# A change to a kernel

A Trainium2 kernel in raw Bass. Each change is traced through the code before it is run; then its result is given, and at the end why.

## The inputs

From the reference program:

~~~python
D_MODEL = 1024
BATCH = 1
SEQ = 512
DEPTH = 2
DEC_BATCH = 8
DEC_SEQ = 8
PAST_LEN = 512
PAGE_SIZE = 128
HEAD_DIM = 64
ML_HEADS = 4
RW_HEADS = 4
NSA_HEADS = 8
NSA_KV_HEADS = 2
NSA_GROUP = NSA_HEADS // NSA_KV_HEADS
ML_WIDTH = ML_HEADS * HEAD_DIM
RW_WIDTH = RW_HEADS * HEAD_DIM
NSA_WIDTH = NSA_HEADS * HEAD_DIM
KV_WIDTH = NSA_KV_HEADS * HEAD_DIM
MIX_WIDTH = ML_WIDTH + RW_WIDTH + NSA_WIDTH
ML_CHUNK = 64
ML_CONV = 4
ML_NORM_EPS = 1e-6
RW_LORA_W = 64
RW_LORA_A = 64
RW_LORA_G = 128
RW_GN_EPS = 64e-5
CMP_LEN = 32
CMP_STRIDE = 16
CMP_HID = 128
SEL_BLOCK = 64
SEL_TOPN = 8
WINDOW = 512
Q_BLOCK = 64
ROPE_THETA = 10000.0
D_FF = 2816
N_EXPERTS = 8
TOP_K = 2
D_EXP = 1408
RMS_EPS = 1e-6
NEG = -1e30
SEL_NEG = -1e9
FORCE_BONUS = 1e3
ML_COLS = 4 * ML_WIDTH + 2 * ML_HEADS
RW_COLS = 3 * RW_WIDTH + RW_LORA_W + RW_LORA_A + RW_LORA_G
NSA_COLS = NSA_WIDTH + 6 * KV_WIDTH + 3 * NSA_HEADS
N_IN = ML_COLS + RW_COLS + NSA_COLS
~~~

The reference program's inputs, by name, type and shape:

~~~text
x_prompt: float32 [1, 512, 1024]
x_sample: float32 [8, 8, 1024]
cache_nsa_kv: float32 [2, 40, 128, 4, 2, 64]
cache_win_kv: float32 [2, 8, 512, 2, 2, 64]
state_mlstm_C: float32 [2, 8, 4, 64, 64]
state_mlstm_n: float32 [2, 8, 4, 64]
state_mlstm_m: float32 [2, 8, 4]
state_mlstm_conv: float32 [2, 8, 3, 512]
state_rwkv_S: float32 [2, 8, 4, 64, 64]
state_rwkv_shift: float32 [2, 8, 1024]
page_table: int32 [8, 4]
norm_mix_w: float32 [2, 1024]
w_in: float32 [2, 1024, 3360]
ml_conv_w: float32 [2, 4, 512]
ml_conv_b: float32 [2, 512]
ml_b_i: float32 [2, 4]
ml_b_f: float32 [2, 4]
ml_norm_w: float32 [2, 256]
rw_mu: float32 [2, 1024]
rw_w0: float32 [2, 256]
rw_w2: float32 [2, 64, 256]
rw_a0: float32 [2, 256]
rw_a2: float32 [2, 64, 256]
rw_g2: float32 [2, 128, 256]
rw_k_k: float32 [2, 256]
rw_k_a: float32 [2, 256]
rw_r_k: float32 [2, 4, 64]
rw_ln_w: float32 [2, 256]
rw_ln_b: float32 [2, 256]
nsa_cmp_pos: float32 [2, 2, 32, 64]
nsa_cmp_w1: float32 [2, 2, 2048, 128]
nsa_cmp_w2: float32 [2, 2, 128, 64]
w_out: float32 [2, 1024, 1024]
norm_ffn_w: float32 [2, 1024]
ffn_w1: float32 [1, 1024, 2816]
ffn_w3: float32 [1, 1024, 2816]
ffn_w2: float32 [1, 2816, 1024]
moe_router: float32 [1, 1024, 8]
moe_w1: float32 [1, 8, 1024, 1408]
moe_w3: float32 [1, 8, 1024, 1408]
moe_w2: float32 [1, 8, 1408, 1024]
norm_final_w: float32 [1024]
~~~

## The kernel

This version passes the check below. Parts that the changes do not touch are left out, as marked.

~~~python
from contextlib import ExitStack
import numpy as np
import concourse.bass as bass
from concourse import mybir
F32 = mybir.dt.float32
F32R = mybir.dt.float32r
I32 = mybir.dt.int32
ALU = mybir.AluOpType
ACT = mybir.ActivationFunctionType
AX = mybir.AxisListType
P = 128
D = 1024
# ... lines 13 to 21 left out
DEPTH = 2
PAST = 512
PAGES = PAST // P
HD = 64
CMP = 31
STRIDE = 16
CLEN = 32
# ... lines 29 to 31 left out
SCALE = HD ** -0.5
# ... lines 33 to 38 left out
for _name, _w in (("nmix", 8), ("nffn", 8), ("convw", 16), ("convb", 4), ("mu", 8), ("w0", 2), ("a0", 2),
                  ("kk", 2), ("ka", 2), ("rk", 2), ("lnw", 2), ("lnb", 2), ("mlw", 2), ("gb", 1), ("flag", 1),
                  ("cpos", 32)):
    _v[_name] = _n
    _n += _w
NV = _n
VEC = dict(_v)
def tables():
# ... lines 47 to 50 left out
    c["onesbd"] = (i[:, None] // HD == i[None, :] // HD) * 1.0
    rot = np.zeros((P, P))
    for o in (0, HD):
        for d in range(HD // 2):
            rot[o + d + HD // 2, o + d] = -1.0
            rot[o + d, o + d + HD // 2] = 1.0
    c["rot"] = rot
    pos = np.concatenate([np.arange(SEQ), np.tile(PAST + np.arange(TS), NB)]).astype(np.float32)
    half = HD // 2
    inv = (np.float32(10000.0) ** (-np.arange(half, dtype=np.float32) / np.float32(half))).astype(np.float32)
# ... lines 61 to 80 left out
    c["bd65"] = np.tile((i[:, None] // HD == b65[None, :]) * 1.0, (1, 2))
# ... lines 82 to 84 left out
    cm = (np.arange(CMP) * STRIDE + CLEN - 1)[None, None, :] <= (np.arange(PT)[None, :, None] * P + i[:, None, None])
# ... lines 86 to 95 left out
    cs, ss = np.arange(CMP) * STRIDE, np.arange(NBLK) * HD
    ov = np.clip(np.minimum(cs[:, None] + CLEN, ss[None, :] + HD) - np.maximum(cs[:, None], ss[None, :]), 0, None)
# ... lines 98 to 101 left out
    for j in range(2):
        s = np.zeros((4, P))
        s[2 * j, :HD] = 1.0
        s[2 * j + 1, HD:] = 1.0
# ... lines 106 to 111 left out
def table_layout():
    at, col = {}, 0
    for k, v in tables().items():
        at[k] = (col, v.shape[0], v.shape[1])
        col += v.shape[1]
    return at, col
# ... lines 118 to 130 left out
class Space:
    def __init__(self, buf, start, end):
        self.buf, self.at, self.end = buf, start, end
    def take(self, *dims):
        n = int(np.prod(dims))
        assert self.at + n <= self.end, (self.at, n, self.end)
        v = self.buf[:, self.at:self.at + n]
        self.at += n
        if len(dims) == 2:
            v = v.rearrange("p (a b) -> p a b", b=dims[1])
        elif len(dims) == 3:
            v = v.rearrange("p (a b c) -> p a b c", b=dims[1], c=dims[2])
        elif len(dims) == 4:
            v = v.rearrange("p (a b c d) -> p a b c d", b=dims[1], c=dims[2], d=dims[3])
        return v
def build(nc, A):
    with ExitStack() as ctx:
# ... lines 148 to 152 left out
        def S(name):
            if name not in sems:
                part = name.startswith(FIRST)
                if part or name.startswith(SECOND):
                    if used[part] == len(shared):
                        shared.append(ctx.enter_context(nc.semaphore(f"part_{len(shared)}")))
                    sems[name] = shared[used[part]]
                    used[part] += 1
                else:
                    sems[name] = ctx.enter_context(nc.semaphore(name))
            return sems[name]
        def sb(name, cols):
            return ctx.enter_context(nc.sbuf_tensor(name, [P, cols], F32))
        ARENA = 21000
        place, at_ = {}, 2560 // 4
        for name, n_ in (("tab", TAB_W), ("x", KD * T), ("n", KD * T), ("cols", NCH * T), ("small", 1400),
                         ("h", 5 * 2 * 256), ("arena", ARENA), ("page", NB * PAGES)):
            place[name] = at_
            at_ += -(-n_ // 8) * 8
        def put_at(name, n_, at, dt=F32, rows=P):
            return nc.alloc_sbuf_tensor_at(name, [rows, n_], dt, offset=4 * at)
# ... lines 174 to 178 left out
        h_buf = put_at("h_buf", 5 * 2 * 256, place["h"])
        arena = put_at("arena", ARENA, place["arena"])
        page_buf = put_at("page_buf", NB * PAGES, place["page"], I32, 1)
# ... lines 182 to 184 left out
        xl_buf = put_at("xl_buf", KD * T, place["arena"] + XL_AT, F32R)
        whl_buf = put_at("whl_buf", 6 * UNIT, place["arena"] + 3 * UNIT, F32R)
# ... lines 187 to 189 left out
        ps_buf = ctx.enter_context(nc.psum_tensor("ps_buf", [P, 8, 512], F32))
# ... lines 191 to 201 left out
        HB = h_buf[:, :].rearrange("p (m i c) -> p m i c", m=2, i=5)
        sm = Space(small, 0, 1400)
        vec = sm.take(NV)
# ... lines 205 to 208 left out
        n64 = sm.take(40)
        n64b = sm.take(40)
        decb = sm.take(2, 12)
        posb = sm.take(4)
# ... lines 213 to 230 left out
        assert sm.at <= 1400
        def V(name, k=0, lo=0, hi=P):
            c = VEC[name] + k
            return vec[lo:hi, c:c + 1]
        def bank(i, n=512, rows=P):
            return ps_buf[0:rows, i, 0:n]
        sync = nc.sync
        hsp = Space(h_buf, 0, 2560)
# ... lines 239 to 242 left out
        sp1 = Space(arena, 3 * UNIT + 2 * 2 * KD * P, XL_AT)
# ... lines 244 to 249 left out
        sp2 = Space(arena, 0, ARENA)
# ... lines 251 to 263 left out
        den = sp2.take(8)
        sp3 = Space(arena, 0, ARENA)
        rw_w = sp3.take(2, 256)
        ra = sp3.take(2, T)
# ... lines 268 to 273 stand in the diff
        nbt = sp3.take(2, T)
        kht = sp3.take(2, T)
        e3 = sp3.take(2, T)
        tk_flat = sp3.take(5 * 3 * 256)
        TK = tk_flat.rearrange("p (i c) -> p i c", i=5)
        XU = sp3.take(2, 256)
        S0 = sp3.take(256)
        mid = sp3.take(2, 4)
# ... lines 282 to 285 left out
        Dt = [cols_buf[:, c + 2560:c + 3072] for c in RW_AT]
        S0s = sp3.take(2, NB, P)
        rmask = sp3.take(NB, 64)
        Yb = [sp3.take(512), cols_buf[:, RW_AT[1] + 3072:RW_AT[1] + 3584]]
# ... lines 290 to 301 stand in the diff
        cvt = sp4.take(8, 2, HD)
        cvbd = sp4.take(2, 4 * HD)
        cw2 = sp4.take(2, HD)
        qrs = sp4.take(2, NB * 32)
        svt = sp4.take(5, P)
        wvt = sp4.take(5, P)
        osamp = sp4.take(2, P)
# ... lines 309 to 315 stand in the diff
        svq = [sp5.take(4, PAGES, P), lo_c.take(4, PAGES, P)]
        wvq = [sp5.take(4, 4, P), after_cmp.take(4, 4, P)]
        Sb = sp5.take(3, T)
        PTb = sp5.take(3, 5, P)
        obr = sp5.take(8, HD)
        oacc = sp5.take(4, 4, P)
        Cb = oacc[:, 0, 0, :].rearrange("p (m k) -> p m k", m=4)
        PTc = oacc[:, 1, :, :]
        qrot = Space(cols_buf, 0, 4 * T).take(4, T)
        sp6 = Space(arena, 9 * UNIT, XL_AT)
# ... lines 326 to 332 left out
        htmp = Space(cols_buf, 2 * FC * T, NCH * T).take(2, T)
        def raw(slot, nk):
            return arena[:, slot * UNIT:slot * UNIT + nk * P]
# ... lines 336 to 340 left out
        def split_lo(g, slot, rslot, nk, size, *sig):
            g(nc.gpsimd.tensor_tensor(part(slot, 1, nk, size), raw(rslot, nk), part(slot, 0, nk, size).bitcast(F32),
                                      ALU.subtract), *sig)
# ... lines 344 to 352 left out
        def unit_products(slot, nk, size, xh, xl, b, before=None):
# ... lines 354 to 367 left out
        def norm_act(a, tag, rs, final=False):
# ... lines 369 to 374 left out
            a(ac.activation(rs, rs, ACT.Sqrt), S(tag + "_root"))
# ... lines 376 to 384 left out
        def norm_dve(v, tag, rs, w, final=False):
# ... lines 386 to 389 left out
            v(ve.reciprocal(rs, rs))
            for k in range(KD + 1):
# ... lines 392 to 395 left out
                if k and not final:
                    ve.wait_ge(S(tag + "_hi"), k)
                    v(ve.tensor_tensor(XL[:, k - 1, :], ntmp[:, (k - 1) % 3, :], XH[:, k - 1, :].bitcast(F32), ALU.subtract),
# ... lines 399 to 423 left out
        def proj_act(a):
            for c in range(2):
                proj_hi(a, c)
            for c in range(NCH):
# ... lines 428 to 433 left out
                if c < 4 or 8 <= c < 16:
                    pad, k, h = (qkpad, c, 3) if c < 4 else (rwpad, c - 8, 1)
                    a(nc.scalar.copy(pad[:, k, h:h + HALF], bank(b, HALF)))
                    a(nc.scalar.copy(pad[:, k, h + HALF:h + SEQ], bank(b + 1, rest)))
                    a(nc.scalar.copy(pad_s(pad, k, h, h), s64), S("proj_out"))
                elif c == CGATE:
                    a(nc.scalar.activation(halves(cols[:, c, :]), two(b), ACT.Identity, bias=V("gb")), S("proj_out"))
# ... lines 441 to 445 left out
            for c in range(4):
                a(nc.scalar.activation(cols[:, c, :], cols[:, c, :], ACT.Silu))
                if c >= 2:
                    a(nc.scalar.mul(cols[:, c, :], cols[:, c, :], SCALE))
        def proj_dve(v):
# ... lines 451 to 472 left out
            for c in range(8):
                ve.wait_ge(S("proj_out"), 8 + c + 1)
                for y, pad in both(8 + c):
                    n = SEQ if pad is pad_p else TS
                    now = pad(rwpad, c, 1, 1, n)
                    v(ve.tensor_tensor(y, pad(rwpad, c, 1, 0, n), now, ALU.subtract))
# ... lines 479 to 482 left out
        def onehot(h, n):
            return ident[0:4, h:h + 1].to_broadcast([4, n])
# ... lines 485 to 487 left out
        def rows_dve(v):
# ... lines 489 to 503 left out
            v(ve.scalar_tensor_tensor(r(RL), r(RF), 0.0, r(RL), ALU.min, ALU.subtract))
# ... lines 505 to 511 left out
            v(ve.tensor_copy(til(RP, P, SEQ), R[0:4, RM, P - 1:SEQ - P:P].unsqueeze(2).to_broadcast([4, PT - 1, P])))
            v(ve.tensor_copy(seg(RP), m0_in[0:4, :].unsqueeze(2).to_broadcast([4, NB, TS])))
            v(ve.tensor_tensor(r(RU), r(RB), r(RM), ALU.subtract))
            v(ve.tensor_tensor(r(RI), r(RU), r(RP), ALU.add))
            v(ve.tensor_tensor(G[0:4, :], ig, r(RB), ALU.subtract))
# ... lines 517 to 520 left out
            v(ve.tensor_tensor(til(RT), G[0:4, 0:SEQ].rearrange("p (c t) -> p c t", t=P),
                               seg12[0:4, 0, 0:4].unsqueeze(2).to_broadcast([4, 4, P]), ALU.add))
            v(ve.tensor_tensor(seg(RT), G[0:4, SEQ:T].rearrange("p (b t) -> p b t", t=TS),
                               seg12[0:4, 0, 4:12].unsqueeze(2).to_broadcast([4, NB, TS]), ALU.add), S("exp_args"))
# ... lines 525 to 539 left out
        def ml_pe():
# ... lines 541 to 554 left out
            for i, (t0, n) in enumerate(TILES):
# ... lines 556 to 562 left out
                last.then_inc(S("ml_logd"), 1)
                for h in range(4):
                    j, f = h // 2, h % 2
                    last = pe.matmul(ps_buf[0:n, 1 + f, j * n:j * n + n], cols[64 * f:64 * f + 64, CK + j, t0:t0 + n],
                                     cols[64 * f:64 * f + 64, CQ + j, t0:t0 + n], start=True, stop=True)
# ... lines 568 to 573 stand in the diff
                    o = ps_buf[0:n, 3, j * 130:j * 130 + 130]
                    if i < 4:
                        pe.matmul(o, qs[:, j, t0:t0 + n], Cp[:, j * 130:j * 130 + 130], start=True, stop=False)
                    else:
                        pe.wait_ge(S("ml_qmask"), j + 1)
# ... lines 579 to 581 left out
                    if j == 0:
                        pe.wait_ge(S("ml_S"), i + 1)
# ... lines 584 to 593 left out
                else:
                    for j in range(2):
                        pe.wait_ge(S("ml_vm"), j + 1)
                        for g in range(3):
                            nb = min(3, NB - 3 * g)
# ... lines 599 to 606 stand in the diff
                ac.wait_ge(S("ml_logd"), i + 1)
                ac.wait_ge(S("ml_kv_out"), 5)
                for h in range(4):
                    idx = (h % 2) * 2 + h // 2
                    a(ac.activation(DT[0:n, idx * n:idx * n + n], ps_buf[0:n, 0, h * n:h * n + n], ACT.Exp,
# ... lines 612 to 618 stand in the diff
            v(ve.memset(v1, 1.0))
            v(ve.memset(h_buf[:, :], 0.0), S("ml_state"))
            ve.wait_ge(S("ml_cols"), 1)
            v(ve.tensor_copy(GT[:, 0:4, :], bank(0).rearrange("p (i c) -> p i c", c=P)))
            v(ve.tensor_copy(GT[0:64, 4, :], ps_buf[0:64, 1, 0:P]))
# ... lines 624 to 628 left out
            for i, (t0, n) in enumerate(TILES):
                ve.wait_ge(S("ml_kv"), i + 1)
                v(ve.tensor_tensor(wk[0:n, i, :].rearrange("p (h d) -> p h d", h=4),
                                   ps_buf[0:n, 7, 0:256].rearrange("p (h d) -> p h d", h=4),
                                   GT[0:n, i, 32:36].unsqueeze(2).to_broadcast([n, 4, HD]), ALU.mult))
                v(ve.tensor_copy(v1[0:n, i, :].rearrange("p (h d) -> p h d", h=4)[:, :, 0:HD],
                                 ps_buf[0:n, 7, 256:512].rearrange("p (h d) -> p h d", h=4)), S("ml_kv_out"))
            for i, (t0, n) in enumerate(TILES):
                if i == 4:
                    v(ve.tensor_tensor(qmask, qs[:, 0, SEQ:T].unsqueeze(1).to_broadcast([P, NB, NS_TOK]),
# ... lines 639 to 641 left out
                for f in range(2):
                    v(ve.tensor_tensor(STb[0:n, 2 * f * n:2 * f * n + 2 * n], ps_buf[0:n, 1 + f, 0:2 * n],
                                       DT[0:n, 2 * f * n:2 * f * n + 2 * n], ALU.mult), *([S("ml_S")] if f else []))
                if i == 4:
                    ve.wait_ge(S("ml_qmask_used"), 1)
                    v(ve.tensor_tensor(qmask, qs[:, 1, SEQ:T].unsqueeze(1).to_broadcast([P, NB, NS_TOK]),
# ... lines 648 to 650 left out
                v(ve.tensor_copy(den[0:n, 4:8], num[:, :, HD]))
                v(ve.scalar_tensor_tensor(den[0:n, 0:4], den[0:n, 4:8], -1.0, den[0:n, 4:8], ALU.mult, ALU.max))
                v(ve.tensor_tensor(den[0:n, 0:4], den[0:n, 0:4], GT[0:n, i, 64:68], ALU.max))
                v(ve.reciprocal(den[0:n, 4:8], den[0:n, 0:4]))
                v(ve.tensor_tensor(HB[0:n, 0, i, :].rearrange("p (h d) -> p h d", h=4), num[:, :, 0:HD],
                                   den[0:n, 4:8].unsqueeze(2).to_broadcast([n, 4, HD]), ALU.mult))
                if i < 4:
# ... lines 658 to 662 left out
                    v(ve.tensor_tensor(Cp, Cp, tb("bd65"), ALU.mult), S("ml_state"), S("ml_h"))
                else:
                    for j in range(2):
                        v(ve.tensor_tensor(vm[0:64], v1[0:64, 4, 130 * j:130 * j + 130].unsqueeze(1).to_broadcast([64, NB, 130]),
                                           tb("segsb", 64).unsqueeze(2).to_broadcast([64, NB, 130]), ALU.mult), S("ml_vm"))
                        ve.wait_ge(S("ml_add"), 5 + j)
                        v(ve.tensor_tensor(Cs[:, j], Cs[:, j], decb[:, j, 4:12].unsqueeze(2).to_broadcast([P, NB, 130]), ALU.mult))
# ... lines 670 to 707 left out
        def rwprep_act(a):
# ... lines 709 to 712 left out
            for j in range(2):
                a(ac.activation(halves(e3[:, j, :]), two(2 * j), ACT.Sqrt))
            ac.sem_inc(S("rw_kk_len"), 1)
            ac.wait_ge(S("rw_w_pre"), 1)
            for j in range(2):
                a(ac.activation(halves(rcumx[:, j, :]), two(4 + 2 * j), ACT.Sigmoid, bias=V("w0", j)),
                  *([S("rw_decay")] if j else []))
            ac.wait_ge(S("rw_a_pre"), 1)
            for j in range(2):
                a(ac.activation(halves(ra[:, j, :]), two(2 * j), ACT.Sigmoid, bias=V("a0", j)),
# ... lines 723 to 735 left out
        def rwprep_dve(v):
# ... lines 737 to 740 left out
            v(ve.tensor_scalar(omka, vec[:, VEC["ka"]:VEC["ka"] + 2], -1.0, 1.0, ALU.mult, ALU.add))
            ve.wait_ge(S("rw_kk_len"), 1)
            v(ve.tensor_scalar(e3, e3, 1e-12, None, ALU.max))
            v(ve.reciprocal(e3, e3))
# ... lines 745 to 756 left out
            v(ve.tensor_tensor(rcumx, rcum, kht, ALU.subtract))
            for j in range(2):
                v(ve.tensor_copy(mid[:, j, :], rcum[:, j, P // 2 - 1:SEQ:P]))
            for buf in (rcum, rcumx):
                for j in range(2):
                    w = buf[:, j, 0:SEQ].rearrange("p (c t) -> p c t", t=P)
                    v(ve.tensor_tensor(w, w, mid[:, j, :].unsqueeze(2).to_broadcast([P, PT, P]), ALU.subtract))
# ... lines 764 to 769 left out
            for j in range(2):
                for dst, a0, b0 in krv(j, 0):
                    n = min(P, b0 - a0)
                    v(ve.tensor_tensor(dst, nbt[:, j, a0:b0].rearrange("p (i t) -> p i t", t=n),
                                       rcumx[:, j, a0:b0].rearrange("p (i t) -> p i t", t=n), ALU.mult))
# ... lines 775 to 779 left out
            for j in range(2):
                for dst, a0, b0 in krv(j, 1):
                    n = min(P, b0 - a0)
                    v(ve.tensor_tensor(dst, cols[:, CR + j, a0:b0].rearrange("p (i t) -> p i t", t=n),
                                       rcum[:, j, a0:b0].rearrange("p (i t) -> p i t", t=n), ALU.mult))
# ... lines 785 to 796 left out
        def rw_pe():
            pe = nc.tensor
            rounds = [0, 0]
            for group in RW_GROUPS:
                for s_, i in enumerate(group):
                    t0, n = TILES[i]
                    if s_:
                        pe.wait_ge(S("rw_tile" if group[0] else "rw_rows_out"), group[0] or len(TILES))
# ... lines 805 to 811 left out
                for s_, i in enumerate(group):
# ... lines 813 to 817 left out
                n, L = TILES[group[0]][1], levels(group[0])
                for k in range(1, L):
                    for s_ in range(len(group)):
# ... lines 821 to 826 left out
                    for s_ in range(len(group)):
                        pe.wait_ge(S(f"rw_Y_out_{s_}"), rounds[s_])
                        for b, l_, r_ in ((1, Dt, Yb), (2, Yb, Dt)):
                            if b == 2 or k < L - 1:
                                for q in range(4):
                                    c = slice(q * n, q * n + n)
                                    last = pe.matmul(ps_buf[0:n, 4 * s_ + b, c], l_[s_][0:n, c], r_[s_][0:n, c],
                                                     start=True, stop=True)
                        last.then_inc(S(f"rw_DD_{s_}"), 1)
                for s_, i in enumerate(group):
# ... lines 837 to 897 left out
        def rw_dve(v):
# ... lines 899 to 901 left out
            for group in RW_GROUPS:
                n, L = TILES[group[0]][1], levels(group[0])
                mask = tb("rwp" if n == P else "rws", n)[:, 0:2 * n].unsqueeze(1).to_broadcast([n, 2, 2 * n])
                def lev(k):
                    return tb("lev", n)[:, P * k:P * k + n].unsqueeze(1).to_broadcast([n, 4, n])
# ... lines 907 to 912 left out
                for s_, i in enumerate(group):
# ... lines 914 to 916 left out
                    v(ve.tensor_tensor(q4(Dt[s_]), q4(Dt[s_]), ident[0:n, 0:n].unsqueeze(1).to_broadcast([n, 4, n]), ALU.add),
                      S("rw_D1"))
                for s_, i in enumerate(group):
# ... lines 920 to 929 left out
                pair = len(group) == 2
                for k in range(1, L):
# ... lines 932 to 937 left out
                    if k < L - 1:
                        grow(1, Dm, 0, S("rw_level_0"))
                    grow(2, Dt, 0)
                    if pair:
# ... lines 942 to 947 stand in the diff
                for i in group:
                    rw_tile_dve(v, i)
        def rw_tile_dve(v, i):
            ve = nc.vector
            t0, n = TILES[i]
            def spread(dst, j, which, sig):
                v(ve.tensor_tensor(dst, kr(j, 4, which, 64).unsqueeze(1).to_broadcast([P, NB, 64]),
# ... lines 955 to 975 left out
            if i == 4:
                for j in range(2):
                    if j:
                        ve.wait_ge(S("rw_add"), 1)
                    for m, src in ((umask, XU[0:64, 1, P * j:P * j + P]), (vmask, TK[0:64, 4, 512 + P * j:512 + P * j + P])):
                        v(ve.tensor_tensor(m[0:64], src.unsqueeze(1).to_broadcast([64, NB, P]),
                                           tb("segsb", 64).unsqueeze(2).to_broadcast([64, NB, P]), ALU.mult))
                    ve.sem_inc(S("rw_umask"), 1)
                ve.wait_ge(S("rw_add"), 2)
                for j in range(2):
                    for g in range(2):
                        w = S0s[:, j, 4 * g:4 * g + 4, :]
# ... lines 988 to 1006 stand in the diff
                    for a0, b0 in ((0, SEQ), (SEQ, T)):
                        b = bank(2 * (2 * m + j) + (a0 > 0), b0 - a0)
                        o = hmix[:, 2 * m + j, a0:b0]
                        if m == 0:
                            v(ve.scalar_tensor_tensor(o, b, V("mlw", j), cols[:, CO + j, a0:b0], ALU.mult, ALU.mult))
                        else:
                            v(ve.tensor_scalar(o, b, V("lnw", j), V("lnb", j), ALU.mult, ALU.add))
# ... lines 1014 to 1025 stand in the diff
                        o = ps_buf[:, b, t0:t0 + n] if i < 4 else ps_buf[:, b + 1, 0:n]
                        last = pe.transpose(o, HB[0:n, m, i, P * j:P * j + P], ident[0:n, 0:n])
                    last.then_inc(S("hn_T"), 1)
        ROPED = [(CNQ, 0), (CNQ + 1, 1), (CNQ + 2, 2), (CNQ + 3, 3), (CSK, None), (CWK, None)]
        def cmp_pe():
            pe = nc.tensor
            for r_, (c, _) in enumerate(ROPED):
                if r_ >= 2:
# ... lines 1034 to 1048 stand in the diff
                    o = ps_buf[0:n, 2 * w, i * P:i * P + P] if i < 4 else ps_buf[0:n, 2 * w + 1, 0:P]
                    last = pe.transpose(o, cols[:, c, t0:t0 + n], ident)
            last.then_inc(S("at_vrows"), 1)
            pe.wait_ge(S("at_gspread"), 4)
            for q in range(2):
                last = pe.matmul(ps_buf[:, 4, 24 * q:24 * q + 24], rtmp2[64:88, P * q:P * q + P], ident[64:88, 64:88], start=True, stop=True)
            last.then_inc(S("at_gates"), 1)
            pe.wait_ge(S("at_vrows_out"), 1)
# ... lines 1057 to 1070 stand in the diff
            pe.wait_ge(S("cw2_in"), 16)
            for g in range(2):
                pe.matmul(ps_buf[64 * g:64 * g + 64, g, 0:9 * CMP], cw2[:, 0, :], hid[:, g, :], start=True, stop=True)
                for s_ in range(8):
                    pe.matmul(ps_buf[0:CMP, 2 + g, 64 * s_:64 * s_ + 64], hid[:, 2 + g, CMP * s_:CMP * s_ + CMP],
                              cw2[:, 1, :], start=True, stop=True)
                for h in range(4):
                    last = pe.matmul(ps_buf[32 * h:32 * h + CMP, 4 + g, 0:64], hid[:, 2 + g, CMP * 8:CMP * 9],
                                     cw2[:, 1, :], start=True, stop=True)
            last.then_inc(S("cmp_kv"), 1)
        def cmp_act(a):
# ... lines 1082 to 1087 left out
            for w, dst in enumerate((svt, wvt)):
                a(ac.copy(dst[:, 0:4, :], bank(2 * w).rearrange("p (i c) -> p i c", i=4)))
                a(ac.copy(dst[0:64, 4, :], ps_buf[0:64, 2 * w + 1, 0:P]))
            ac.sem_inc(S("at_vrows_out"), 1)
            for w, src in ((0, None), (1, qrot)):
                for i in range(4):
                    s_ = cols[:, CNQ + i, SEQ:T] if src is None else qrot[:, i, SEQ:T]
                    dst = qrs[:, w, :].rearrange("p (b i t) -> p b i t", i=4, t=TS)[:, :, i, :]
# ... lines 1096 to 1102 stand in the diff
                ve.wait_ge(S("rope_rot"), r_ + 1)
                b = 2 * (r_ % 2)
                dst = cols[:, c, :] if q is None else qrot[:, q, :]
                v(ve.tensor_tensor(halves(rtmp), two(b), halves(tb("sin")), ALU.mult))
# ... lines 1107 to 1121 stand in the diff
                v(ve.tensor_reduce(sgate[:, q, :, :], sg24.rearrange("p (g i k) -> p g k i", g=2, i=4), AX.X, ALU.add),
                  *([S("at_rows_out")] if q else []))
# ... lines 1124 to 1129 stand in the diff
            ve.wait_ge(S("cmp_kv"), 1)
            for g in range(2):
                v(ve.tensor_copy(ckT[64 * g:64 * g + 64, 0:9 * CMP], ps_buf[64 * g:64 * g + 64, g, 0:9 * CMP]))
                v(ve.tensor_copy(cvt[0:CMP, :, g, :], ps_buf[0:CMP, 2 + g, :].rearrange("p (s d) -> p s d", s=8)))
                for h in range(4):
                    r_ = slice(32 * h, 32 * h + CMP)
                    v(ve.tensor_copy(cvbd[r_, g, 64 * h:64 * h + 64], ps_buf[r_, 4 + g, 0:64]))
# ... lines 1137 to 1144 left out
        def at_pe():
            pe = nc.tensor
            def scores(u):
# ... lines 1148 to 1151 left out
                if br == 0:
                    lo = 64 * g
                    for h in range(4):
                        last = pe.matmul(ps_buf[:, b, 32 * h:32 * h + 32], cols[lo:lo + 64, CNQ + h, t0:t0 + P],
                                         ckT[lo:lo + 64, 8 * CMP:9 * CMP + 1], start=True, stop=True)
                else:
                    lo = 64 * g
                    pe.matmul(bank(b, n), qrot[lo:lo + 64, h, t0:t0 + P], cols[lo:lo + 64, CSK if br == 1 else CWK, 0:n],
# ... lines 1160 to 1199 left out
        def at_act(a):
            ac = nc.scalar
            for s_ in range(1, NU + 2):
                if s_ <= NU:
# ... lines 1204 to 1209 left out
                    else:
# ... lines 1211 to 1213 left out
                        a(ac.activation(Sb[:, u % 3, 0:width(u)], bank(u % 3, width(u)), ACT.Exp,
                                        bias=stat[:, u % 4, 1:2], accum_out=sums[:, i % 2, br, m:m + 1]), S("at_exp"))
                if s_ >= 2:
# ... lines 1217 to 1221 left out
                    a(ac.copy(PTb[:, u % 3, 0:n // P, :], bank(3 + u % 2, n).rearrange("p (c t) -> p c t", t=P)),
                      S("at_PT"))
        def at_dve(v):
            ve = nc.vector
            for s_ in range(NU + 5):
                if s_ < NU:
# ... lines 1228 to 1230 left out
                    if br:
                        v(ve.tensor_reduce(stat[:, u % 4, 1:2], bank(u % 3, width(u)), AX.X, ALU.max, negate=True), S("at_max"))
                    else:
# ... lines 1234 to 1236 left out
                        v(ve.tensor_tensor(w, bank(u % 3, P).rearrange("p (m k) -> p m k", m=4),
                                           tb("cma")[:, 32 * i:32 * i + 32].unsqueeze(1).to_broadcast([P, 4, 32]), ALU.add))
                        v(ve.tensor_reduce(cmax[:, 0:4], w, AX.X, ALU.max))
                        v(ve.tensor_tensor(w, w, cmax[:, 0:4].unsqueeze(2).to_broadcast([P, 4, 32]), ALU.subtract), S("at_max"))
                if 1 <= s_ <= NU and UNITS[s_ - 1][1] == 0:
# ... lines 1242 to 1246 left out
                    v(ve.tensor_tensor(w, w, tb("cm1")[:, 32 * i:32 * i + 32].unsqueeze(1).to_broadcast([P, 4, 32]), ALU.mult),
                      S("at_seen"))
                    v(ve.tensor_reduce(total, w, AX.X, ALU.add))
                    v(ve.tensor_scalar(total, total, 1e-30, None, ALU.max))
                if ends_branch(s_ - 4):
# ... lines 1252 to 1254 left out
                    v(ve.reciprocal(wbr, sums[:, i % 2, br, :]))
                    v(ve.tensor_tensor(wbr, wbr, gates[:, i, br::3], ALU.mult))
                    ve.wait_ge(S("at_pv"), u + 1)
                    for g in range(2):
                        dst = oacc[:, i, :, 64 * g:64 * g + 64]
                        src = ps_buf[:, 5 + br, 256 * g:256 * g + 256].rearrange("p (h d) -> p h d", h=4)
                        f_ = wbr[:, 4 * g:4 * g + 4].unsqueeze(2).to_broadcast([P, 4, HD])
# ... lines 1262 to 1267 left out
            for h in range(4):
                ve.wait_ge(S("at_oT"), h + 1)
                v(ve.tensor_copy(hmix[:, 4 + h, 0:SEQ], bank(h)))
# ... lines 1271 to 1273 left out
        def sa_pe():
            pe = nc.tensor
            def scores(u):
# ... lines 1277 to 1281 left out
                if br == 1 and g == 0:
                    for b in range(4):
                        pe.wait_ge(S(f"qpages_{4 * q + b}"), 16 * 2 * PAGES)
# ... lines 1285 to 1290 left out
                pe.matmul(bank(k + 1, 64), qrs[lo:lo + 64, 1, 128 * q:128 * q + 128], cols[lo:lo + 64, kc, SEQ:T],
# ... lines 1292 to 1299 left out
            def weigh(u):
# ... lines 1301 to 1306 left out
                for b in range(4):
                    o = ps_buf[32 * b:32 * b + 32, 6 + u % 2, 0:64]
                    r_ = slice(32 * b, 32 * b + 32)
                    for c in range(4):
                        pe.matmul(o, PTb[:, u % 3, c, r_], vq[q][:, b, c, lo:lo + 64], start=c == 0, stop=False)
                    last = pe.matmul(o, PTb[0:64, u % 3, 4, r_], vt[0:64, 4, lo:lo + 64], start=False, stop=True)
                last.then_inc(S("sa_pv"), 1)
            for g, q in CU:
                lo = 64 * g
                for b in range(4):
                    last = pe.matmul(ps_buf[32 * b:32 * b + 32, 6 + g, 32 * q:32 * q + CMP],
                                     qrs[lo:lo + 64, 0, 128 * q + 32 * b:128 * q + 32 * b + 32],
                                     ckT[lo:lo + 64, CMP * (4 * q + b):CMP * (4 * q + b) + CMP], start=True, stop=True)
# ... lines 1320 to 1322 left out
            for m in range(4):
                last = pe.transpose(ps_buf[0:CMP, 6, P * m:P * m + P], Cb[:, m, 0:CMP], ident)
# ... lines 1325 to 1327 left out
            for m, (g, q) in enumerate(CU):
                for b in range(4):
                    pe.matmul(ps_buf[32 * b:32 * b + 32, 7, 64 * m:64 * m + 64], PTc[0:CMP, m, 32 * b:32 * b + 32],
                              cvt[0:CMP, 4 * q + b, g, :], start=True, stop=True)
                last = pe.matmul(ps_buf[:, 6, 16 * m:16 * m + 9], PTc[0:CMP, m, :], tb("ov"), start=True, stop=True)
# ... lines 1333 to 1349 left out
        def sa_act(a):
            ac = nc.scalar
            def turned(u):
# ... lines 1353 to 1355 left out
                a(ac.copy(PTb[:, u % 3, 0:4, :], bank(4).rearrange("p (c t) -> p c t", t=P)))
                a(ac.copy(PTb[0:64, u % 3, 4, :], ps_buf[0:64, 5, 0:P]), S("sa_PT"))
            def exponentials(u):
                ac.wait_ge(S("sa_max"), u + 1)
                a(ac.activation(Sb[:, u % 3, :], Sb[:, u % 3, :], ACT.Exp, bias=stat[:, u % 4, 1:2],
                                accum_out=stat[:, u % 4, 2:3]), S("sa_exp"))
            ac.wait_ge(S("sa_c_max"), 1)
            a(ac.activation(Cb[:, :, 0:CMP], Cb[:, :, 0:CMP], ACT.Exp), S("sa_c_exp"))
            exponentials(0)
            ac.wait_ge(S("sa_c_T"), 1)
            a(ac.copy(PTc[0:CMP, :, :], ps_buf[0:CMP, 6, :].rearrange("p (m t) -> p m t", m=4)), S("sa_c_PT"))
# ... lines 1367 to 1370 left out
        def sa_dve(v):
            ve = nc.vector
            def masked(u):
# ... lines 1374 to 1378 left out
                if br == 1:
                    v(ve.tensor_tensor(w[:, 0:512].rearrange("p (s k) -> p s k", s=8),
                                       bank(k).rearrange("p (s k) -> p s k", s=8),
                                       kbias[:, 2 * g + q, :].unsqueeze(2).to_broadcast([P, 8, HD]), ALU.add))
                else:
                    v(ve.tensor_copy(w[:, 0:512], bank(k)))
                    v(ve.tensor_tensor(w[:, 0:8], w[:, 0:8], tb("winm"), ALU.add))
                v(ve.tensor_tensor(w[:, SEQ:T], bank(k + 1, 64), tb("newm")[:, 64 * q:64 * q + 64], ALU.add))
                v(ve.tensor_reduce(stat[:, u % 4, 1:2], w, AX.X, ALU.max, negate=True), S("sa_max"))
            def add(u):
# ... lines 1389 to 1391 left out
                v(ve.reciprocal(st[:, 3:4], st[:, 2:3]))
# ... lines 1393 to 1395 left out
                v(ve.scalar_tensor_tensor(o, bank(6 + u % 2, 64), st[:, 3:4], o, ALU.mult, ALU.add), S("sa_acc"))
            def rows4(w, n):
                return w.unsqueeze(2).to_broadcast([P, 4, n])
            rank = tb("rank")[:, 0:6].unsqueeze(1).to_broadcast([P, 4, 6])
            v(ve.memset(kbias, 0.0))
            ve.wait_ge(S("sa_c_scores"), 1)
            raw_c = [ps_buf[:, 6 + g, 0:64].rearrange("p (q k) -> p q k", q=2)[:, :, 0:CMP] for g in range(2)]
            for g in range(2):
                v(ve.tensor_reduce(cmax[:, 2 * g:2 * g + 2], raw_c[g], AX.X, ALU.max))
            for g in range(2):
                v(ve.tensor_tensor(Cb[:, 2 * g:2 * g + 2, 0:CMP], raw_c[g],
                                   cmax[:, 2 * g:2 * g + 2].unsqueeze(2).to_broadcast([P, 2, CMP]), ALU.subtract),
# ... lines 1408 to 1410 left out
            v(ve.tensor_reduce(csum, Cb[:, :, 0:CMP], AX.X, ALU.add))
            v(ve.reciprocal(csum, csum))
            v(ve.tensor_tensor(Cb[:, :, 0:CMP], Cb[:, :, 0:CMP], rows4(csum, CMP), ALU.mult), S("sa_c_p"))
# ... lines 1414 to 1416 left out
            for g in range(2):
                v(ve.tensor_tensor(osamp[:, :, 64 * g:64 * g + 64],
                                   ps_buf[:, 7, 128 * g:128 * g + 128].rearrange("p (q d) -> p q d", q=2),
                                   sgate[:, :, g, 0].unsqueeze(2).to_broadcast([P, 2, HD]), ALU.mult))
# ... lines 1421 to 1827 left out
def pack(inp):
# ... lines 1829 to 1831 left out
    at, w = table_layout()
# ... lines 1833 to 1893 left out
    cw1 = n["nsa_cmp_w1"].reshape(DEPTH, 2, CLEN // 2, 2, HD, P).transpose(0, 3, 4, 1, 2, 5)
# ... lines 1895 to 1958 left out
~~~

## The check

Each version is built for the chip and then run in the instruction-level simulator with its race detector on. The run must end, and the outputs must be finite and agree with the reference within bounds. A version can fail by a data race, a semaphore race, a deadlock, NaN or inf, wrong values, a read of memory that it has not written, or a refusal by the build. The simulator fills memory that was never written with NaN and refuses most reads of bytes that still belong to an earlier tile.

## Change 1, to the kernel above

~~~diff
--- before.py
+++ after.py
@@ -268,6 +268,7 @@
         rg = sp3.take(2, T)
         rcum = sp3.take(2, T)
         rcumx = sp3.take(2, T)
+        hsq_at = sp3.at
         rkk = sp3.take(2, T)
         rk2 = sp3.take(2, T)
         KR = sp3.take(2, 2 * T)
@@ -290,12 +291,12 @@
         kmask = cols_buf[:, 2048:2560].rearrange("p (b t) -> p b t", b=NB)
         umask = cols_buf[:, 0:1024].rearrange("p (b c) -> p b c", b=NB)
         vmask = cols_buf[:, 1024:2048].rearrange("p (b c) -> p b c", b=NB)
-        hsq = tk_flat[:, 0:2560].rearrange("p (g d) -> p g d", d=HD)
+        hsq = arena[:, hsq_at:hsq_at + 1280].rearrange("p (g d) -> p g d", d=HD)
         def kr(j, i, which, n, lo=0, hi=P):
             o = 2 * TILES[i][0] + which * n
             return KR[lo:hi, j, o:o + n]
         sp4 = Space(arena, 0, ARENA)
-        ckb = sp4.take(9 * PAGES, 2, 2, HD)
+        ckb = sp4.take(9 * PAGES + 1, 2, 2, HD)
         cw1 = sp4.take(2, CLEN // 2, P)
         hid = sp4.take(4, 9 * CMP)
         ckT = sp4.take(9 * CMP + 1)
@@ -309,7 +310,7 @@
         after_cmp = Space(arena, sp4.at, ARENA)
         rtmp = sp4.take(T)
         rtmp2 = sp4.take(2 * P)
-        sp5 = Space(arena, 0, 9 * 1024 + 4096 + 4 * 9 * CMP)
+        sp5 = Space(arena, 0, 9 * 1024 + 256 + 4096 + 4 * 9 * CMP)
         lo_c = Space(cols_buf, 4 * T, CNQ * T)
         skq = [sp5.take(4, 512), lo_c.take(4, 512)]
         wkq = [sp5.take(4, 512), lo_c.take(4, 512)]
@@ -568,6 +569,7 @@
                 last.then_inc(S("ml_kq"), 1)
                 if i == 4:
                     pe.wait_ge(S("ml_state_in"), 32)
+                    pe.wait_ge(S("ml_h"), 4)
                 else:
                     pe.wait_ge(S("ml_state"), i + 1)
                 for j in range(2):
@@ -599,8 +601,6 @@
                             last = pe.matmul(ps_buf[:, 4 + g, 0:nb * 130], wk[0:64, 4, 128 * j:128 * j + 128],
                                              vm[0:64, 3 * g:3 * g + nb, :], start=True, stop=True)
                         last.then_inc(S("ml_add"), 1)
-                if i < 4:
-                    pe.wait_ge(S("ml_h"), i + 1)
         def ml_act(a):
             ac = nc.scalar
             for i, (t0, n) in enumerate(TILES):
@@ -612,7 +612,7 @@
                                     bias=GT[0:n, i, h:h + 1]))
                 ac.sem_inc(S("ml_D"), 1)
                 if i < 4:
-                    ac.wait_ge(S("ml_h"), i + 1)
+                    ac.wait_ge(S("ml_S"), i + 1)
         def ml_dve(v):
             ve = nc.vector
             v(ve.memset(Cp, 0.0))
@@ -942,6 +942,8 @@
                         ve.wait_ge(S("rw_DD_1"), rounds[1])
                         if k < L - 1:
                             grow(1, Dm, 1, S("rw_level_1"))
+                        if group[0] == 0 or k == 1:
+                            head_norm(v, 0, k - 1 if group[0] == 0 else HN_STEPS - 1)
                 ve.sem_inc(S("rw_inv"), 1)
                 if pair:
                     grow(2, Dt, 1, S("rw_inv"))
@@ -988,19 +990,31 @@
                         v(ve.tensor_tensor(w, w, ps_buf[:, 2 * j + g, 0:512].rearrange("p (b c) -> p b c", b=4), ALU.add))
                     v(ve.tensor_tensor(S0s[:, j], S0s[:, j], prod[:, j, 4:12].unsqueeze(2).to_broadcast([P, NB, P]), ALU.mult))
                 ve.sem_inc(S("rw_final"), 1)
+        HN_STEPS = 7
+        def head_norm(v, m, step):
+            ve = nc.vector
+            hb = h_buf[:, 1280 * m:1280 * m + 1280].rearrange("p (g d) -> p g d", d=HD)
+            mean, var = n64[:, 20 * m:20 * m + 20], n64b[:, 20 * m:20 * m + 20]
+            if step == 0:
+                v(ve.tensor_reduce(mean, hb, AX.X, ALU.add))
+                v(ve.tensor_scalar(mean, mean, 1.0 / HD, None, ALU.mult))
+            if step == 1:
+                v(ve.tensor_tensor(hb, hb, mean.unsqueeze(2).to_broadcast([P, 20, HD]), ALU.subtract))
+            if step == 2:
+                v(ve.tensor_tensor(hsq, hb, hb, ALU.mult))
+            if step == 3:
+                v(ve.tensor_reduce(var, hsq, AX.X, ALU.add))
+            if step == 4:
+                v(ve.tensor_scalar(var, var, 1.0 / HD, 64e-5 if m else 1e-6, ALU.mult, ALU.add), S("hn_var"))
+            if step == 5:
+                ve.wait_ge(S("hn_root"), m + 1)
+                v(ve.reciprocal(var, var))
+            if step == 6:
+                v(ve.tensor_tensor(hb, hb, var.unsqueeze(2).to_broadcast([P, 20, HD]), ALU.mult), S("hn_done"))
         def hn_dve(v):
             ve = nc.vector
-            hb = h_buf[:, :].rearrange("p (g d) -> p g d", d=HD)
-            v(ve.tensor_reduce(n64, hb, AX.X, ALU.add))
-            v(ve.tensor_scalar(n64, n64, 1.0 / HD, None, ALU.mult))
-            v(ve.tensor_tensor(hb, hb, n64.unsqueeze(2).to_broadcast([P, 40, HD]), ALU.subtract))
-            v(ve.tensor_tensor(hsq, hb, hb, ALU.mult))
-            v(ve.tensor_reduce(n64b, hsq, AX.X, ALU.add))
-            v(ve.tensor_scalar(n64b[:, 0:20], n64b[:, 0:20], 1.0 / HD, 1e-6, ALU.mult, ALU.add))
-            v(ve.tensor_scalar(n64b[:, 20:40], n64b[:, 20:40], 1.0 / HD, 64e-5, ALU.mult, ALU.add), S("hn_var"))
-            ve.wait_ge(S("hn_root"), 1)
-            v(ve.reciprocal(n64b, n64b))
-            v(ve.tensor_tensor(hb, hb, n64b.unsqueeze(2).to_broadcast([P, 40, HD]), ALU.mult), S("hn_done"))
+            for step in range(HN_STEPS):
+                head_norm(v, 1, step)
             for m in range(2):
                 for j in range(2):
                     ve.wait_ge(S("hn_T"), 2 * m + j + 1)
@@ -1014,12 +1028,14 @@
                             v(ve.tensor_tensor(o, o, rcumx[:, j, a0:b0], ALU.add))
                             v(ve.tensor_tensor(o, o, rg[:, j, a0:b0], ALU.mult))
         def hn_act(a):
-            nc.scalar.wait_ge(S("hn_var"), 1)
-            a(nc.scalar.activation(n64b, n64b, ACT.Sqrt), S("hn_root"))
+            for m in range(2):
+                nc.scalar.wait_ge(S("hn_var"), m + 1)
+                var = n64b[:, 20 * m:20 * m + 20]
+                a(nc.scalar.activation(var, var, ACT.Sqrt), S("hn_root"))
         def hn_pe():
             pe = nc.tensor
-            pe.wait_ge(S("hn_done"), 1)
             for m in range(2):
+                pe.wait_ge(S("hn_done"), m + 1)
                 for j in range(2):
                     for i, (t0, n) in enumerate(TILES):
                         b = 2 * (2 * m + j)
@@ -1034,15 +1050,6 @@
                     pe.wait_ge(S("rope_out"), r_ - 1)
                 b = 2 * (r_ % 2)
                 wide(b, tb("rot"), cols[:, c, :]).then_inc(S("rope_rot"), 1)
-                if 1 <= r_ < 5:
-                    if r_ == 1:
-                        pe.wait_ge(S("cw1_in"), 16)
-                    j = (r_ - 1) // 2
-                    for p_ in range(8 * ((r_ - 1) % 2), 8 * ((r_ - 1) % 2) + 8):
-                        w_ = VEC["cpos"] + 16 * j + p_
-                        last = pe.matmul(ps_buf[:, 5 + j, 0:1], cw1[:, j, p_, :], vec[:, w_:w_ + 1], start=p_ == 0, stop=p_ == 15)
-                    if r_ == 4:
-                        last.then_inc(S("cmp_pos"), 1)
             pe.wait_ge(S("rope_out"), 6)
             for w, c in enumerate((CSV, CWV)):
                 for i, (t0, n) in enumerate(TILES):
@@ -1057,14 +1064,14 @@
             pe.wait_ge(S("cmp_in"), 2)
             for b in range(NB):
                 pe.wait_ge(S(f"pages_{b}"), 16 * PAGES)
-            pe.wait_ge(S("cmp_bias"), 1)
+            pe.wait_ge(S("cw1_in"), 16)
             for j in range(2):
                 if j:
                     pe.wait_ge(S("at_rows_out"), 1)
                 for g in range(2):
                     for half in range(2):
                         for p_ in range(8):
-                            last = pe.matmul(bank(4 * j + 2 * g + half, 9 * 32), cw1[:, j, 8 * half + p_, :],
+                            last = pe.matmul(bank(4 * j + 2 * g + half, 9 * 32 + 8), cw1[:, j, 8 * half + p_, :],
                                              ckb[:, :, j, g, p_::8], start=p_ == 0, stop=p_ == 7)
                     last.then_inc(S("cmp_hid"), 1)
             pe.wait_ge(S("cmp_silu"), 4)
@@ -1096,7 +1103,7 @@
                     a(ac.copy(dst, s_.rearrange("p (b t) -> p b t", t=TS)))
             for u in range(4):
                 ac.wait_ge(S("cmp_sum"), u + 1)
-                a(ac.activation(hid[:, u, :], hid[:, u, :], ACT.Silu, bias=posb[:, u // 2:u // 2 + 1]), S("cmp_silu"))
+                a(ac.activation(hid[:, u, :], hid[:, u, :], ACT.Silu, bias=posb[:, u:u + 1]), S("cmp_silu"))
         def cmp_dve(v):
             ve = nc.vector
             for r_, (c, q) in enumerate(ROPED):
@@ -1107,15 +1114,17 @@
                 v(ve.tensor_tensor(dst, cols[:, c, :], tb("cos"), ALU.mult))
                 v(ve.tensor_tensor(dst, dst, rtmp, ALU.add), S("rope_out"))
             v(ve.memset(cvbd, 0.0))
+            v(ve.memset(ckb[:, 9 * PAGES, :, :, :], 0.0))
+            for g in range(2):
+                v(ve.tensor_copy(ckb[:, 9 * PAGES, :, g, 0:16],
+                                 vec[:, VEC["cpos"]:VEC["cpos"] + 32].rearrange("p (j t) -> p j t", j=2)))
             v(ve.memset(ckT[:, 9 * CMP:], 0.0))
             for j in range(2):
                 for g in range(2):
                     for parity in range(2):
-                        v(ve.tensor_copy(ckb[64 * parity:64 * parity + 64, 8 * PAGES:, j, g, :],
+                        v(ve.tensor_copy(ckb[64 * parity:64 * parity + 64, 8 * PAGES:9 * PAGES, j, g, :],
                                          cols[64 * g:64 * g + 64, CCK + j, parity:SEQ:2].rearrange("p (c t) -> p c t", t=HD)))
                 ve.sem_inc(S("cmp_in"), 1)
-            ve.wait_ge(S("cmp_pos"), 1)
-            v(ve.tensor_copy(posb[:, 0:2], ps_buf[:, 5:7, 0]), S("cmp_bias"))
             ve.wait_ge(S("at_gates"), 1)
             for q in range(2):
                 v(ve.tensor_tensor(sg24, ps_buf[:, 4, 24 * q:24 * q + 24], tb("rowi"), ALU.mult))
@@ -1124,6 +1133,8 @@
             for u in range(4):
                 ve.wait_ge(S("cmp_hid"), u + 1)
                 h = hid[:, u, :].rearrange("p (s c) -> p s c", c=CMP)
+                v(ve.tensor_copy(posb[:, u:u + 1], ps_buf[:, 2 * u, 288:289]))
+                v(ve.tensor_tensor(posb[:, u:u + 1], posb[:, u:u + 1], ps_buf[:, 2 * u + 1, 289:290], ALU.add))
                 both = [bank(2 * u + half, 9 * 32).rearrange("p (s c) -> p s c", c=32) for half in range(2)]
                 v(ve.tensor_copy(h, both[0][:, :, 0:CMP]))
                 v(ve.tensor_tensor(h, h, both[1][:, :, 1:32], ALU.add), S("cmp_sum"))
~~~

### Trace

1. Hunks in order.
- `hsq_at = sp3.at` is recorded before `rkk`. `hsq` becomes 1280 columns of the arena there, instead of 2560 of `tk_flat`.
- `ckb` gains a 37th chunk, and `sp5`'s end grows by 256.
- `ml_pe` drops the wait on `ml_h` after each tile and adds `ml_h` ≥ 4 at tile 4. `ml_act` waits on `ml_S` instead of `ml_h`.
- `rw_dve` calls `head_norm(v, 0, step)` inside the level loop.
- `hn_dve` becomes seven steps, for m = 1 only. `hn_act` and `hn_pe` wait per m on `hn_var` and `hn_done`.
- `cmp_pe` loses the position matmuls with `cmp_pos`, and the wait on `cmp_bias`. The hidden matmul is 8 columns wider. `posb` is filled per u from PSUM columns 288 and 289.

2. `hsq` placement. With T = 576, `rw_w` takes 512, and `ra`, `rg`, `rcum` and `rcumx` take 1152 each, so `hsq_at` = 5120 and `hsq` covers 5120 to 6400. That is all of `rkk` (5120 to 6272) and 128 columns of `rk2`. The printed `rw_dve` and `rw_pe` lines read `Dt`, `Yb`, `KR`, `TK` and `XU`, but neither of those two. Whether a left-out line of `rw_pe` or a page DMA touches them during the m = 0 or m = 1 square is not shown. This stays open.

3. `ckb` arithmetic. 37 × 256 = 9472 = 9 × 1024 + 256, which agrees with the new `sp5` bound. The operand `ckb[:, :, j, g, p_::8]` is 37 × 8 = 296 columns against `9 * 32 + 8` = 296. That is 1184 bytes of fp32 and fits one 2 KiB bank.

4. Does the bias come out of the right columns? Column 288 is chunk 36 at t = p_, weighted by `cw1[:, j, p_]` in half 0. It sums over p_ = 0..7 with cpos t = 0..7. Column 289 in half 1 is t = 8 + p_, weighted by `cw1[:, j, 8 + p_]`. `posb[:, u]` adds 288 of bank 2u and 289 of bank 2u + 1, and bank 4j + 2g + half equals 2u + half. The sum equals the removed 16-step product. The memset and the copies into chunk 36 come before `ve.sem_inc(S("cmp_in"), 1)`, and PE waits on `cmp_in` ≥ 2. The `tensor_tensor` adding `posb` has one PSUM input, which is legal. The SiLU waits on `cmp_sum`, which the last DVE write of each u carries. Removing `cmp_pos` and `cmp_bias` takes both waits with it, and the `cw1_in` wait is put back before the hidden products.

5. The `ml` waits. Can tile i + 1 overwrite bank 3 before DVE reads tile i? PE waits `ml_state` ≥ i + 1 for that bank. `ml_state` is 1 after the memset, then gains 1 on the same instruction as `ml_h`, so the old order is kept there. At tile 4 `ml_h` ≥ 4 serves. Banks 1 and 2 at tile i + 1 come after PE's own `ml_S` wait for tile i, which follows both products. `DT` is rewritten by ACT only after `ml_S` ≥ i + 1, after DVE's two reads of it. Bank 0 is read before `ml_D`, and the DVE products on `DT` precede `ml_S`. These close.

6. Head-norm steps, run by hand. A pair group starting at 0 with n = 128 has L = `levels(0)`, whose body is left out. Seven is the value that fits `HN_STEPS`: k = 1..6 gives steps 0..5, and step 6 comes at k = 1 of group (2, 3), where the condition `group[0] == 0 or k == 1` holds. So step 4 raises `hn_var` to 1 at k = 5. Step 5 at k = 6 executes `ve.wait_ge(S("hn_root"), m + 1)`, which is `hn_root` ≥ 1, on the Vector queue while group (0, 1) is still unfinished.

7. Who raises `hn_root`? Only `a(nc.scalar.activation(var, var, ACT.Sqrt), S("hn_root"))` in `hn_act`. Before the change its first wait was on an `hn_var` raised in `hn_dve`, after all of `rw_dve`. No hunk moves the call of `hn_act` or puts the square root into an ACT function of the rw phase. So `hn_act` sits where it sat, behind whatever ACT does for rw.

8. Does ACT work in the rw phase? PE waits on `rw_Y_out_{s_}` each level and on `rw_rows_out` up to `len(TILES)`. Both are evacuations of PE results from PSUM into `Yb` and `TK`, which only ScalarE or VectorE can do, since the Trainium skill's PSUM page bars GpSimd and DMA. The printed DVE level lines evacuate `Dm` and `Dt` with `rw_level_0` and `rw_inv`, not `Yb`. The code between `rw_pe` and `rw_dve` is left out; the ml and cmp phases around it are written as pe, act, dve. An ACT role is the likely reading, but not a printed one.

9. Following that reading: DVE stops at step 5, before `ve.sem_inc(S("rw_inv"), 1)` for group (0, 1) and before `rw_tile_dve`. PE cannot pass the inverse, and cannot begin group (2, 3), whose slot 1 waits `rw_tile` ≥ 2. ACT's remaining rw copies, at least the `Yb` copies of group (2, 3), wait on PE. ScalarE is a strict FIFO by the skill's PSUM page, so `hn_act` behind those copies is never reached. `hn_root` stays 0 and DVE waits for ever. A place for `hn_act` ahead of the rw copies would have hung the passing version, because its `hn_var` came only after they were used.

10. Remaining places. In `hn_pe`, `hn_done` ≥ 1 then 2 matches step 6 of each m. `hb` at 1280·m matches `HB`'s m layout, and `n64` and `n64b` slices of 20 fit 40. The epsilons keep their halves (1e-6 for m = 0, 64e-5 for m = 1). No fault here.

11. Weighing. The cycle DVE (step 5) → ACT (`hn_act`) → ACT's rw copies → PE → DVE is met on every schedule if ACT serves the rw phase. The possible overlap of `hsq` with early page loads or reads of `rkk` ranks below it, resting on unseen lines. The compression and ml hunks close. The forecast is a hang in the first rw group, with the left-out ACT code as the main uncertainty.

Verdict before the run: it deadlocks (chance of passing: 23 in 100).

### Result

The version failed with a data race.

~~~text
PsumBankConflict: PSUM bank conflict (core 0): DVE READ(ps_buf) and the earlier PE WRITE(ps_buf) both use PSUM bank 0, partitions 0-31, and nothing orders them: the earlier instruction is PE instruction #2019 and engine DVE is only synchronized with PE instructions through #2015.
Prior Instruction I-7218 :  PE Matmult out=[dt.float32@ps_buf_set+384:[[4096, 128], [1, 128]]] in=[dt.float32@tab_49_set:[[6374, 128], [1, 128]], dt.float32@h_buf_54_set+768:[[2560, 128], [1, 128]]] start_tensor_calc=True stop_tensor_calc=True is_transpose=True tile_size=(128, 128) tile_position=(0, 0) 
Current Instruction I-1250 : DVE TensorTensor wait:S[part_74]>=2 out=[dt.float32@arena_55_set+17800:[[21000, 128], [1, 512]]] in=[dt.float32@arena_55_set+17800:[[21000, 128], [1, 512]], dt.float32@ps_buf_set:[[4096, 128], [1, 512]]] op=AluOpType.add  update:S[dve_chain]++1
~~~

## Trying a fix

PE #2019 is a transpose from `h_buf`+768 to `ps_buf`+384: `hn_pe`, m = 0, j = 0, i = 3, bank 0. The DVE add at arena+17800 is `S0s[:, 0, 0:4, :]` reading bank 0 in `rw_tile_dve` for tile 4. It waits for `rw_add` ≥ 2 and is ordered with PE only through #2015. Formerly `hn_done` ≥ 1 followed all of DVE's rw work. Now step 6 for m = 0 raises it in group (2, 3), so that wait no longer covers DVE's reads of tile 4's products. Banks 0 to 3 are exposed, which are those of m = 0. As long as the m = 0 transposes write banks 0 to 3, PE needs an edge after those reads. `rw_final` supplies it and still lets the m = 0 transposes precede the m = 1 statistics. For m = 1, `hn_done` ≥ 2 already follows them.

~~~diff
--- before.py
+++ after.py
@@ -1036,4 +1036,6 @@
             pe = nc.tensor
             for m in range(2):
+                if m == 0:
+                    pe.wait_ge(S("rw_final"), 1)
                 pe.wait_ge(S("hn_done"), m + 1)
                 for j in range(2):
~~~

`rw_final` is raised after all four adds out of banks 0 to 3, and DVE reaches it after `rw_add` ≥ 2, which PE raises before `hn_pe`, so no cycle forms. The printed code raises it once. A left-out earlier increment would weaken the count. The larger risk is a hidden fault: `hsq` at 5120 to 6400 now lies under later `ckb` pages, whose loads are left out and could begin before the m = 1 square is finished. Chance of passing: 77 in 100.

The patched version passed the check.

The pass confirms that `rw_final` ≥ 1 supplies the missing order; the patched version was not run on a chip. The patch cures the fault: PE writes banks 0 to 3 only after DVE's four adds. It gives up only an overlap of the m = 0 transposes with tile 4's state update, and waits also for the last `prod` multiplies. A wait on `hn_var` ≥ 2 would serve too, with more order. Whether a left-out line also increments `rw_final` is not printed, but the accepted run shows that none lets the wait through before DVE's reads.

## Why change 1 failed

The rule is in the message and on the Trainium skill's PSUM page: two engines in one bank and quadrant at once collide, and a read can return wrong data. Before the change the single `hn_done`, raised in `hn_dve` after all of `rw_dve`, kept the transposes behind DVE's last rw reads. On a chip the products may also be overwritten before they are added, so wrong values could result (not run).

The trace in hindsight. Step 10 went wrong: it tested `pe.wait_ge(S("hn_done"), m + 1)` for counts and stopped at "No fault here", without asking what the old single wait had protected. The printed `ps_buf[:, 2 * j + g, 0:512]` beside `b = 2 * (2 * m + j)` showed the shared banks.

Step 9's cycle, and with it step 11's forecast of a hang, is refuted by the first run: DVE had reached tile 4's adds, so the wait on `hn_root` in head-norm step 5 had been met. The patched version keeps the same `head_norm` lines and ends. Step 8's likely reading falls with it, as far as it gives ScalarE the `Yb` copies of group (2, 3). With those copies ahead of `hn_act` this version would hang as step 9 says, and with `hn_act` ahead of them the version before the change would have hung. ScalarE may still make the copies that raise `rw_rows_out`, since PE waits for all of them before the second tile of group (0, 1). The lines that would show it are left out. The overlap of `hsq` left open in step 2 also stands in the patched version, which the check accepted.

To carry over. When one completion signal is split so that its first half rises earlier, list what the waiting engine touches after its wait, by bank and quadrant in PSUM, and check that every conflicting earlier access by another engine is still ordered before it, by the earlier signal or by another wait.
